# A change to a kernel

A Trainium2 kernel in raw Bass. Each change is traced through the code before it is run; then its result is given, and at the end why.

## The inputs

From the reference program:

~~~python
D_MODEL = 1024
BATCH = 1
SEQ = 256
DEPTH = 2
CTX_LEN = 256
GRID_W = 64
N_MIXERS = 2
N_LAYERS_A = (DEPTH + 1) // 2
N_LAYERS_B = DEPTH // 2
BRANCH_WIDTH = D_MODEL
DA_HEAD_DIM = 64
DA_HEADS = BRANCH_WIDTH // (2 * DA_HEAD_DIM)
DA_QK_WIDTH = DA_HEADS * 2 * DA_HEAD_DIM
DA_IN_WIDTH = 2 * DA_QK_WIDTH + 2 * BRANCH_WIDTH
GQ_HEAD_DIM = 128
GQ_HEADS = BRANCH_WIDTH // GQ_HEAD_DIM
GQ_KV_HEADS = 2
GQ_Q_WIDTH = GQ_HEADS * GQ_HEAD_DIM
GQ_KV_WIDTH = GQ_KV_HEADS * GQ_HEAD_DIM
GQ_IN_WIDTH = GQ_Q_WIDTH + 2 * GQ_KV_WIDTH + BRANCH_WIDTH
ROPE_THETA = 10000.0
Q_BLOCK = 128
NORM_EPS = 1e-6
DEPTH_2 = 1
CHUNK = 64
HEAD_DIM = 64
MIX_WIDTH = D_MODEL
A_WIDTH = MIX_WIDTH // 2
B_WIDTH = MIX_WIDTH - A_WIDTH
A_HEADS = A_WIDTH // HEAD_DIM
B_HEADS = B_WIDTH // HEAD_DIM
KV_LATENT = 128
IDX_HEADS = 4
IDX_DIM = 32
TOPK_MAX = 256
NUM_BUCKETS = 32
MAX_DISTANCE = 128
ROPE_BASE = 10000.0
RMS_EPS = 1e-6
GN_EPS = 1e-5
IN_WIDTH = sum(IN_SIZES)
_drawn_inputs = setup_inputs
def setup_inputs(seed=0):
    out = dict(first_inputs(seed))
    for name, value in second_inputs(seed + 1).items():
        if name != "x":
            out[name + "_2"] = value
    return out
def setup_inputs(seed=0):
    import zlib
    import numpy as np
    out = dict(_drawn_inputs(seed))
    spreads = {}
    factors = {'b_qk_g': 3.729,
     'q_norm_w_2': 8.0,
     'k_norm_w_2': 8.0,
     'kv_norm_w_2': 8.0,
     'rel_bias_2': 14.674,
     'ret_gn_w_2': 103.063,
     'ret_gn_b_2': 93.225,
     'norm2_w_2': 13.773}
    for name, (base, spread) in spreads.items():
        noise = np.random.default_rng([zlib.crc32(name.encode()), seed]).standard_normal(out[name].shape)
        drawn = base * np.exp(spread * noise) if base else spread * noise
        out[name] = __import__('jax').numpy.asarray(drawn.astype(out[name].dtype))
    for name, factor in factors.items():
        out[name] = (out[name] * factor).astype(out[name].dtype)
    return out
~~~

## The kernel

This version passes the check below. Parts that the changes do not touch are left out, as marked.

~~~python
import math
from contextlib import ExitStack
import concourse.bass as bass
from concourse import mybir
F32 = mybir.dt.float32
F32R = mybir.dt.float32r
ALU = mybir.AluOpType
ACTF = mybir.ActivationFunctionType
AX_X = mybir.AxisListType.X
P = 128
D = 1024
KT = D // P
XT = 2
NT = 4
COLS = 512
HALF_KT = 4
RING = 3
RAW = 6
HEADS = 8
# ... lines 20 to 29 left out
C_SILU, C_PRE, C_ADAB, C_KV, C_SUB, N_COLS = 0, 16, 32, 80, 81, 82
FIRST, SECOND = range(HALF_KT), range(HALF_KT, KT)
class Sequence:
    def __init__(self, moved):
        self.moved, self.count, self.last = moved, {}, None
    def note(self, ins, sem):
        self.count[sem.name] = self.count.get(sem.name, 0) + 1
        self.last = (sem, self.count[sem.name])
    def freed(self, ins, name):
        self.last = self.moved(name)
# ... lines 40 to 48 left out
def loads_plan():
    def both(stage, c):
        return [(stage, c, h) for h in range(2)]
    plan = []
    for c in range(8):
        plan += both("in0", c)
        for t in range(NT):
            if (c, t) in BESIDE_IN0:
# ... lines 57 to 62 stand in the diff
            if stage == "in1" and c < 2:
                plan += both("ada1", 4 + c)
    for j in range(FFN_STEPS):
        plan += [("gu", j, 0), ("gu", j, 1)]
        if j > 0:
            plan.append(("down", j - 1, 0))
    plan.append(("down", FFN_STEPS - 1, 0))
    return plan
GEMM_CHUNKS = {"ada0": 4, "in0": 8, "ada0g": 2, "ada1": 6, "out0": 2, "in1": 5, "out1": 2, "in2": 6, "out2": 2}
def sparse_keys(t):
    return (t + 1) * P
def gemm_tiles(stage, chunk):
    if stage.startswith("ada"):
        return [0]
    if stage == "out0":
# ... lines 78 to 83 left out
STEPS0 = [(n // HEADS + XT * light, n % HEADS) for n in range(XT * HEADS) for light in range(2)]
TILES0 = [0, 2, 1, 3]
FEATURE_TILES = {"turn_o0": TILES0, "turn_o1": [0, 1], "turn_o2": [0, 1], "norm2": [0, 1], "norm3": [0, 1]}
BY_TILE = [(0, 0), (1, 0), (0, 1), (1, 1)]
# ... lines 88 to 93 stand in the diff
RESTS_BESIDE1 = {5: 0, 6: 1, 7: 0, 9: 1, 10: 0, 13: 1, 15: 0}
GATED_BESIDE1 = {4: (3, 0), 8: (3, 1), 11: (4, 0), 15: (4, 1)}
def banks_plan():
    order = {b: [] for b in range(8)}
    place = {}
    def put(name, bank):
        place[name] = (bank, len(order[bank]))
        order[bank].append(name)
# ... lines 102 to 109 left out
    def norm(stage, ks=range(KT)):
        for k in ks:
            put((stage, k), 2 + k % 4)
    def to_feature(stage, tiles):
        for n, t in enumerate(tiles):
# ... lines 115 to 121 left out
    for i, (s, n) in enumerate([(0, 0), (0, 1), (1, 0), (1, 1), (0, 2), (1, 2), (0, 3), (1, 3)]):
# ... lines 123 to 162 left out
    for pair in range(HALF_KT):
# ... lines 164 to 221 left out
    for j in range(FFN_STEPS):
        for t in range(XT):
            put(("gu", j, t), 4 + (t if j > 1 else j))
            put(("turn_h", j, t), 6 + t)
    return place
# ... lines 227 to 233 stand in the diff
    with ctx:
        def sb(name, shape, dt=F32):
            return ctx.enter_context(nc.sbuf_tensor(name, shape, dt))
        def sem(name):
            return ctx.enter_context(nc.semaphore(name))
        with ExitStack() as parts:
            rest_k = parts.enter_context(nc.sbuf_tensor("rest_k", [P, HEADS, NT * P], F32R))
            act_hi = parts.enter_context(nc.sbuf_tensor("act_hi", [P, KT, NT * P], F32R))
            act_lo = parts.enter_context(nc.sbuf_tensor("act_lo", [P, KT, NT * P], F32R))
            w_lo = parts.enter_context(nc.sbuf_tensor("w_lo", [P, RAW, 2048], F32R))
            parts.enter_context(nc.sbuf_tensor("w_hi_place", [P, RING, 2048], F32R))
            round_q = parts.enter_context(nc.sbuf_tensor("round_q", [P, HEADS, NT * P], F32R))
            round_k = parts.enter_context(nc.sbuf_tensor("round_k", [P, HEADS, NT * P], F32R))
            round_v = parts.enter_context(nc.sbuf_tensor("round_v", [P, NT, D], F32R))
            rest_q = parts.enter_context(nc.sbuf_tensor("rest_q", [P, NT * HEADS, P], F32R))
# ... lines 249 to 251 left out
        raw = sb("raw", [P, RAW, 2048])
# ... lines 253 to 320 left out
        psum = ctx.enter_context(nc.psum_tensor("psum", [P, 8, COLS], F32))
        toep_dram = nc.dram_tensor("toep_scratch", (HEADS, COLS), F32, kind="Internal").ap()
        landed = [sem(f"raw_landed{i}") for i in range(RAW)]
# ... lines 324 to 326 left out
        full = [sem(f"bank{b}_full") for b in range(8)]
# ... lines 328 to 354 left out
        s_qc, s_qx, s_again = sem("context_features_rounded"), sem("x_features_rounded"), sem("x_and_ctx_again")
        s_rot0, s_rest0 = sem("x_features_rotated"), sem("x_features_rest")
        s_idle, s_blockhi, s_blocklo = sem("idle_operands_ready"), sem("first_blocks_rounded"), sem("first_blocks_rest")
        s_hi0, s_f0, s_lo0 = sem("first_hi_ready"), sem("first_features_copied"), sem("first_lo_ready")
# ... lines 359 to 364 stand in the diff
            return gate0[:, s, c * COLS:(c + 1) * COLS]
        def mod_rows(l, c):
            if l == 0:
                return mrow[:, c * COLS:(c + 1) * COLS]
# ... lines 369 to 375 left out
        ss_post = {("out0", t): 12 + 2 * t for t in range(NT)}
        ss_post.update({("out1", t): 20 + 2 * t for t in range(XT)})
        ss_lat, ss_ka = 24, 26
        def half_src(stage, c, h):
            rows = slice(h * HALF_KT * P, (h + 1) * HALF_KT * P)
            def cut(w, lo, n):
                return w[rows, lo:lo + n].rearrange("(k p) n -> p k n", p=P)
            if stage == "ada0g":
# ... lines 384 to 390 left out
            if stage in ("out0", "out1"):
# ... lines 392 to 401 left out
        def half_size(key):
            stage, c, _ = key
            return HALF_KT * IN2[c][1] if stage == "in2" else 2048
        def half_width(key):
            stage, c, _ = key
            return IN2[c][1] if stage == "in2" else D if stage == "down" else COLS
        def as_blocks(g, buf, at):
            key = halves[g]
# ... lines 410 to 422 left out
        def split_parts(g):
            key = halves[g]
            at, size = load_no[key] % RAW, half_size(key)
            if key not in ASIDE:
                return [(w_hi[:, slots[g], 0:size], raw[:, at, 0:size], w_lo[:, at, 0:size])]
            parts = []
            for i, buf in enumerate((act_hi, act_lo)):
                r = slice(i * 1024, (i + 1) * 1024)
                parts.append((buf[:, HALF_KT:KT, XT * P:], raw[:, at, r].rearrange("p (k n) -> p k n", k=HALF_KT),
                              w_lo[:, at, r].rearrange("p (k n) -> p k n", k=HALF_KT)))
            return parts
        def raw_view(n):
            return raw[:, n % RAW, 0:half_size(loads[n])].rearrange("p (k n) -> p k n", n=half_width(loads[n]))
        ada0_bufs = [buf.rearrange("p (q k n) -> p q k n", q=2, k=HALF_KT)[:, q]
                     for buf in (act_hi_f32[:], kT[:].rearrange("p h n -> p (h n)"),
# ... lines 438 to 441 left out
        for g, (stage, c, h) in enumerate(halves):
# ... lines 443 to 445 left out
            elif h == 0:
                firsts += 1
                released[g] = (s_wused, firsts)
            else:
                key = (stage, c, 1) if stage == "gu" else (stage, c, gemm_tiles(stage, c)[-1])
                b, n = place[key]
                released[g] = (full[b], n + 1)
        slots, slot_free, last_in, in_ring = [], [], {}, 0
        for g, key in enumerate(halves):
            slots.append(RING if key in ASIDE else in_ring % RING)
            in_ring += key not in ASIDE
            last = last_in.get(slots[g])
            b, n = place[("in1", 2, NT - 1)]
            slot_free.append(released[last] if last is not None else (full[b], n + 1) if key in ASIDE else None)
            last_in[slots[g]] = g
        landed_at, n_landed = {}, [0] * RAW
        for n, (stage, c, h) in enumerate(loads):
            n_landed[n % RAW] += 32 if stage == "gu" else 16
# ... lines 464 to 470 stand in the diff
            elif h == 0:
                firsts += 1
                emptied[n] = (s_adaused, firsts)
            else:
                b, at = place[(stage, c, 0)]
                emptied[n] = (full[b], at + 1)
# ... lines 477 to 479 left out
        for key, width in ([(("norm0", t), 1) for t in range(NT)]
# ... lines 481 to 487 left out
                           + [(("gn", t), 8) for t in range(XT)] + [(("norm3", t), 1) for t in range(XT)]):
            pow_at[key] = (len(pows), n, width)
            pows.append((n, width))
            n += width
# ... lines 492 to 497 stand in the diff
            def load(dst, src, s):
                sp.dma_start(dst, src).then_inc(s, 16)
            def stream(n):
                if n >= RAW:
                    sp.wait_ge(*emptied[n - RAW])
                dst = raw_view(n)
                parts = half_src(*loads[n])
                if len(parts) == 1:
                    sp.dma_start(dst, parts[0]).then_inc(landed[n % RAW], 16)
                else:
                    for i, part in enumerate(parts):
                        sp.dma_start(dst[:, :, i * FFN_COLS:(i + 1) * FFN_COLS], part).then_inc(landed[n % RAW], 16)
            def modulation(c):
                for h in range(2):
# ... lines 512 to 517 stand in the diff
            modulation(0)
            stream(0)
            for t in range(XT):
                load(xs[:, XT + t, :], a["ctx"][0, t * P:(t + 1) * P, :], s_ctxin)
# ... lines 522 to 525 left out
            for n in range(2, RAW):
                stream(n)
            for n in range(RAW, len(loads)):
                if loads[n] == ("ada1", 1, 0):
                    b, at = place[("ada0", 1, 0)]
# ... lines 531 to 536 stand in the diff
                    for t in range(NT):
                        src = a["x"] if t < XT else a["ctx"]
                        load(xs[:, t, :], src[0, (t % XT) * P:(t % XT + 1) * P, :], s_again)
                    load(k_flat[:, 0:D], a["ada_b"][0, 2 * D:3 * D].partition_broadcast(P), s_par1)
# ... lines 541 to 543 left out
                if loads[n] == ("out1", 0, 0):
                    sp.wait_ge(s_res, NT)
                    load(gain2, a["norm1_w_2"][0].partition_broadcast(P), s_gain2)
                if loads[n] == ("gu", 0, 0):
                    b, at = place[("ret_s", HEADS - 1)]
                    sp.wait_ge(full[b], at + 1)
                    load(gain3, a["norm2_w_2"][0].partition_broadcast(P), s_gain3)
                if loads[n] == ("in2", 0, 0):
                    b, at = place[("pv1", XT * HEADS - 1)]
                    sp.wait_ge(full[b], at + 1)
                    load(onehot, a["k_onehot"], s_onehot)
                if loads[n] == ("in2", 3, 0):
                    b, at = place[("bias",)]
                    sp.wait_ge(free[b], at + 1)
                    sp.dma_start(toep_dram, toep).then_inc(s_toepw, 16)
                if loads[n] == ("in2", 5, 0):
                    sp.wait_ge(s_xn, xn_base["norm2"] + XT)
                    load(decay, a["k_decay"], s_par2)
                    sp.wait_ge(s_toepw, 16)
# ... lines 563 to 568 left out
            for t in range(XT):
                for c in range(2):
                    r = slice(c * COLS, (c + 1) * COLS)
                    sp.wait_ge(s_outr, 2 * t + c + 1)
                    sp.dma_start(out[0, t * P:(t + 1) * P, r], xs[:, t, r]).then_inc(s_store, 16)
            sp.wait_ge(s_store, 32 * XT)
        def bank_full(name):
            return full[place[name][0]]
        def bank_free(name):
            return free[place[name][0]]
        def finished(name):
            b, n = place[name]
            return full[b], n + 1
# ... lines 582 to 584 left out
        def tile_cols(t, n=1):
            return slice(t * P, (t + n) * P)
        def features1(stage, k):
            return sc[:, 4 + k % 4, 0:XT * P] if stage == "norm1" else v_flat[:, 2048 + XT * P * (k % 4):2048 + XT * P * (k % 4 + 1)]
# ... lines 589 to 599 stand in the diff
            n = 2 * (2 * c + s)
            return [round_q[:, n + i, :] for i in range(2)]
        def query_rstd(p):
            t, h = divmod(p, HEADS)
            n0 = pow_at[("qk1", h // 4, t)][1] + h % 4
            return rstd[:, n0:n0 + 1]
        def queries1(h, t):
            return [round_q[:, h, tile_cols(XT * rest + t)] for rest in range(2)]
        def keys1(h, cols1):
            return [round_k[:, h, cols1], round_v[:, h, COLS + cols1.start:COLS + cols1.stop]]
        def turned1(c, t):
            if c < 2:
                return [b for b in queries1(slice(4 * c, 4 * c + 4), t)] + [float(P) ** -0.5]
            return keys1(slice(0, 2), tile_cols(t)) + [1.0]
# ... lines 614 to 621 left out
        for stage, count in (("turn_o0", 8), ("norm1", 8), ("norm1c", 8), ("turn_o1", 4), ("norm2", 4),
                             ("turn_o2", 4), ("norm3", 4), ("hidden", 2 * FFN_STEPS)):
# ... lines 624 to 626 left out
        act_of = {"in0": "norm0", "out0": "turn_o0", "in1": "norm1", "out1": "turn_o1", "in2": "norm2",
# ... lines 628 to 644 left out
        def _(pe):
            def begin(name):
                b, n = place[name]
                if n:
                    pe.wait_ge(free[b], n)
                return psum[:, b, :]
            def act_ready(stage, c, t, k):
                src = act_of[stage]
# ... lines 653 to 659 left out
                elif src in act_base:
                    if t == 0:
                        pe.wait_ge(s_act, act_base[src] + k + 1)
                elif k % HALF_KT == 0:
                    pe.wait_ge(*moved((src, t, k // HALF_KT)))
            def gemm_unit(stage, c, t, ks=range(KT)):
# ... lines 666 to 669 left out
                for k in ks:
# ... lines 671 to 675 left out
                    hi, lo = hi_block(g0 + h, kk), lo_block(g0 + h, kk)
                    if stage == "in0" and c in BY_FEATURES:
# ... lines 678 to 682 left out
                        elif k == KT - 1:
                            mm.then_inc(bank_full(name), 1)
# ... lines 685 to 691 left out
                    if k == HALF_KT - 1 and t == (gemm_tiles(stage, c)[-1] if stage != "gu" else XT - 1):
# ... lines 693 to 713 left out
            def mod_columns(l, c):
                rows = mod_rows(l, c)
# ... lines 716 to 722 left out
            def gate_row(l, s, c):
# ... lines 724 to 731 left out
                hi, lo = gate_parts(s, c)
                pe.matmul(o, ones[:], hi, start=True, stop=False)
                pe.matmul(o, ones[:], lo, start=False, stop=True).then_inc(bank_full(name), 1)
            def norm(stage, ks=range(KT)):
# ... lines 736 to 749 left out
                for k in ks:
# ... lines 751 to 753 left out
                    mm.then_inc(bank_full((stage, k)), 1)
            def norm_tile(stage, t):
                pe.wait_ge(s_xn, xn_base[stage] + t + 1)
                for h in range(2):
# ... lines 758 to 761 left out
                    mm.then_inc(bank_full((stage, t, h)), 1)
            def to_feature(stage, tiles, src, parts=(0, 1)):
                for t in tiles:
                    pe.wait_ge(s_tok, tok_base[stage] + feature_no(stage, t) + 1)
                    for h in parts:
# ... lines 767 to 771 left out
                        mm.then_inc(bank_full((stage, t, h)), 1)
            def turn(name, blocks=4):
# ... lines 774 to 777 left out
                mm.then_inc(bank_full(name), 1)
            def turn_probs(name, src, blocks):
# ... lines 780 to 782 left out
                mm.then_inc(bank_full(name), 1)
# ... lines 784 to 791 left out
            pe.transpose(o[:, 0:16], vecs[0:16, :], ident[0:16, 0:16]).then_inc(bank_full(("silu",)), 1)
            stay_awake(1, 6)
            pe.wait_ge(s_cst, 1)
            def norm0_part(n, s):
# ... lines 796 to 801 left out
                mm.then_inc(bank_full(name), 1)
# ... lines 803 to 807 left out
            pe.transpose(o[:, 0:N_COLS], vecs[0:N_COLS, :], ident[0:N_COLS, 0:N_COLS]).then_inc(bank_full(("cols",)), 1)
# ... lines 809 to 832 left out
                        gemm_unit("in0", 0, t, ks=range(2 * n, 2 * n + 2))
            for t in range(XT):
                gemm_unit("in0", 0, t, ks=range(6, KT))
            def scores0(p):
# ... lines 837 to 851 stand in the diff
                    gemm_unit("in0", c, t, ks=range(KT) if c else range(6, KT))
                if (c, t) in BESIDE_IN0:
                    for h in range(2):
                        ada_half(*BESIDE_IN0[(c, t)], h)
                if (c, t) in COLUMNS_IN0:
                    mod_columns(1, COLUMNS_IN0[(c, t)])
                if (c, t) == (5, 2):
                    pe.wait_ge(s_rest0, len(units0))
                    scores0(0)
                    scores0(1)
            def values0(p):
                t, h = STEPS0[p]
                blocks = NT if t < XT else XT
                pe.wait_ge(*moved(("t0", p)))
                o = begin(("pv0", p))
# ... lines 867 to 870 left out
                mm.then_inc(bank_full(("pv0", p)), 1)
            for p in range(NT * HEADS):
                pe.wait_ge(s_comb, p + 1)
                turn_probs(("t0", p), sc[:, 4 + p % 2, :], XT if STEPS0[p][0] >= XT else NT)
# ... lines 875 to 921 left out
            def scores1(p):
# ... lines 923 to 928 left out
                pe.matmul(o, q_lo, k_hi, start=False, stop=True).then_inc(bank_full(("s1", p)), 1)
# ... lines 930 to 978 left out
            def index_dots(t):
                for i in range(4):
                    rows = slice(32 * i, 32 * i + 32)
# ... lines 982 to 1031 left out
            def scores2(t, *steps):
# ... lines 1033 to 1035 left out
                for p, e in o:
                    rows = slice(64 * e, 64 * e + 64)
# ... lines 1038 to 1116 left out
            def down(j, tiles=range(XT)):
# ... lines 1118 to 1120 left out
                for t in tiles:
                    pe.wait_ge(*moved(("turn_h", j, t)))
                    for c in range(2):
                        w = slice(c * COLS, (c + 1) * COLS)
                        o = down_out[(t, c)]
                        for i in range(2):
                            k = 2 * (j % 2) + i
                            x_hi, x_lo = act_hi[:, k, tile_cols(XT + t)], act_lo[:, k, tile_cols(XT + t)]
                            hi, lo = hi_columns(g, i, c), lo_block(g, i)[:, w]
# ... lines 1130 to 1153 left out
        def _(act):
            seq = Sequence(moved)
            done_halves = [0]
            def split_through(g):
                while done_halves[0] <= min(g, len(halves) - 1):
                    n = done_halves[0]
                    at, size = load_no[halves[n]], half_size(halves[n])
# ... lines 1161 to 1163 left out
                    for hi, weights, _ in split_parts(n):
                        ins = act.activation(hi, weights, ACTF.Copy)
# ... lines 1166 to 1176 left out
            def square_sum(name, src, dst_junk, accum=None):
                act.wait_ge(*seq.last)
                if accum is None:
                    ins = act.activation(dst_junk, src, ACTF.Square)
                else:
                    ins = act.activation(dst_junk, src, ACTF.Square, accum_out=accum)
                assert seq.count.get(s_sq.name, 0) == sq_no[name], name
                seq.note(ins.then_inc(s_sq, 1), s_sq)
            def first_hi(n, s):
# ... lines 1186 to 1188 left out
                tokens = tile_cols(XT * s, XT)
                for i, k in enumerate((2 * n, 2 * n + 1)):
                    ps = psum[:, place[name][0], tile_cols(XT * i, XT)]
                    scale, bias = mod[:, 0, 0, k, s:s + 1], mod[:, 0, 1, k, s:s + 1]
                    seq.note(act.activation(act_hi[:, k, tokens], ps, ACTF.Identity, scale=scale, bias=bias).then_inc(s_hi0, 1), s_hi0)
# ... lines 1194 to 1198 left out
            def round_block(h, kk):
                g, at = h, load_no[halves[h]]
                act.wait_ge(landed[at % RAW], landed_at[at])
                hi, weights = (part[:, kk * COLS:(kk + 1) * COLS] for part in split_parts(g)[0][0:2])
                done = s_whi if kk == HALF_KT - 1 else s_blockhi
                seq.note(act.activation(hi, weights, ACTF.Copy).then_inc(done, 1), done)
                if kk == HALF_KT - 1:
                    done_halves[0] += 1
            def to_feature(stage, tiles, parts=(0, 1)):
                for t in tiles:
                    act.wait_ge(*finished(features_used(stage, t)))
                    for h in parts:
                        act.wait_ge(*finished((stage, t, h)))
                        ps = psum[:, place[(stage, t, h)][0], :].rearrange("p (k n) -> p k n", k=HALF_KT)
                        dst = act_hi[:, h * HALF_KT:(h + 1) * HALF_KT, tile_cols(t)]
                        if stage == "turn_o0":
                            ins = act.activation(dst, ps, ACTF.Identity, scale=cols[:, C_SUB:C_SUB + 1], bias=zero[:])
                        else:
                            ins = act.activation(dst, ps, ACTF.Copy)
                        seq.note(ins.then_inc(s_h, 1), s_h)
            def move(dst, name, n=COLS, scale=1.0, wait_for=None):
# ... lines 1220 to 1222 left out
                src = psum[0:dst.shape[0], place[name][0], 0:n]
                if len(dst.shape) == 3:
                    src = src.rearrange("p (k n) -> p k n", k=dst.shape[1])
                seq.freed(act.activation(dst, src, ACTF.Copy, scale=scale).then_inc(bank_free(name), 1), name)
            def tanh_half(dst, name, n=COLS):
                act.wait_ge(*finished(name))
                seq.note(act.activation(dst, psum[:, place[name][0], 0:n], ACTF.Tanh, scale=0.5).then_inc(s_tanh, 1), s_tanh)
            def load(dst, src, s):
                act.dma_start(dst, src).then_inc(s, 16)
# ... lines 1232 to 1236 left out
            seq.note(act.activation(silu_t[:, 1, :], silu_t[:, 0, :], ACTF.Tanh, scale=0.5).then_inc(s_silu, 1), s_silu)
# ... lines 1238 to 1265 left out
            round_block(1, 3)
            move(mod_rows(0, 3), ("ada0", 3, 0))
            first_hi(3, 0)
# ... lines 1269 to 1284 stand in the diff
                    act.wait_ge(s_summed, 2)
                if 1 <= n <= len(units0):
                    round_x(n - 1)
                if 0 <= n < len(units0):
# ... lines 1289 to 1295 left out
            def exp0(p):
                t = STEPS0[p][0]
# ... lines 1298 to 1301 left out
                for s in range(2):
                    b = place[("s0", p, s)][0]
                    seq.freed(act.activation(sc[:, 2 * (p % 2) + s, 0:n], psum[:, b, 0:n], ACTF.Exp,
                                                 bias=nmax[:, p % 2, s:s + 1], accum_out=rsum[:, p % 2, s:s + 1]).then_inc(bank_free(("s0", p, s)), 1), ("s0", p, s))
            def out0(p):
                t, h = STEPS0[p]
# ... lines 1308 to 1311 left out
                seq.note(act.activation(vecs[:], psum[:, place[("pv0", p)][0], 0:P], ACTF.Square, scale=r,
# ... lines 1313 to 1331 left out
            seq.note(act.activation(lam_s[:, 2:4], lam_s[:, 0:2], ACTF.Exp).then_inc(s_lamout, 1), s_lamout)
# ... lines 1333 to 1348 left out
            def out_unit(stage, c, t):
# ... lines 1350 to 1352 left out
                if c == 0:
                    seq.note(act.activation(y_tok[:, t, 0:COLS], ps, ACTF.Copy).then_inc(s_a, 1), s_a)
                act.wait_ge(*seq.last)
                n0 = ss_post[(stage, t)]
                ins = act.activation(zbuf[:, NT - 1, 0:COLS] if c else sc[:, 7, :], ps, ACTF.Square, accum_out=ss[:, n0 + c:n0 + c + 1])
                if c == 0:
                    seq.freed(ins.then_inc(bank_free(name), 1), name)
                else:
                    seq.note(ins.then_inc(s_psq, 1), s_psq)
# ... lines 1362 to 1365 left out
            def norm_square(stage, t, at):
                act.wait_ge(s_res, at + 1)
# ... lines 1368 to 1373 left out
            def modulated1(stage, k):
# ... lines 1375 to 1381 left out
                scale, bias = mod[:, 1, 0, k, s:s + 1], mod[:, 1, 1, k, s:s + 1]
# ... lines 1383 to 1388 left out
                ins = act.activation(features1(stage, k), ps, ACTF.Identity, scale=scale, bias=bias)
# ... lines 1390 to 1410 left out
            def move_turned1(name):
                _, c, t = name
                hi, _, scale = turned1(c, t)
# ... lines 1414 to 1451 left out
            def round_piece(i):
# ... lines 1453 to 1459 left out
                ins = act.activation(hi, weights, ACTF.Copy)
# ... lines 1461 to 1513 left out
            def latent_parts(t):
# ... lines 1515 to 1517 left out
                seq.note(act.activation(cT[:, tile_cols(t)], tp[:, 0:P], ACTF.Copy,
                                         scale=cols[:, C_KV:C_KV + 1]).then_inc(s_a, 1), s_a)
                seq.note(act.activation(iqT[:, tile_cols(t)], tp[:, P:2 * P], ACTF.Copy).then_inc(s_a, 1), s_a)
                seq.freed(act.activation(ikT[:, tile_cols(t)], tp[:, 2 * P:3 * P], ACTF.Copy).then_inc(bank_free(nm), 1), nm)
            def index_relus(t):
                for i in range(4):
# ... lines 1524 to 1526 left out
                    seq.freed(act.activation(relus[:, t, i, 0:n], psum[:, place[nm][0], 0:n], ACTF.Relu,
                                             scale=32.0 ** -0.5).then_inc(bank_free(nm), 1), nm)
# ... lines 1529 to 1633 left out
        def _(pool):
# ... lines 1635 to 1660 left out
        def _(dve):
            seq = Sequence(moved)
            done_halves = [0]
            def split_through(g):
                while done_halves[0] <= min(g, len(halves) - 1):
                    n = done_halves[0]
                    dve.wait_ge(s_whi, n + 1)
                    for hi, weights, rest in split_parts(n):
                        ins = dve.tensor_tensor(rest, weights, hi.bitcast(F32), ALU.subtract)
# ... lines 1670 to 1680 left out
            def split_piece(i):
                n = done_halves[0]
                parts = split_parts(n)
# ... lines 1684 to 1689 left out
                ins = dve.tensor_tensor(rest, weights, hi.bitcast(F32), ALU.subtract)
# ... lines 1691 to 1716 left out
            def to_feature(stage, tiles, parts=(0, 1)):
                for t in tiles:
                    dve.wait_ge(*finished(features_used(stage, t)))
                    for h in parts:
# ... lines 1721 to 1724 left out
                        lo, hi = act_lo[:, r, tile_cols(t)], act_hi[:, r, tile_cols(t)].bitcast(F32)
                        if stage == "turn_o0":
                            ins = dve.scalar_tensor_tensor(out=lo, in0=ps, scalar=cols[:, C_SUB:C_SUB + 1], in1=hi,
                                                           op0=ALU.mult, op1=ALU.subtract)
                        else:
                            ins = dve.tensor_tensor(lo, ps, hi, ALU.subtract)
                        seq.freed(ins.then_inc(bank_free(name), 1), name)
            def rope(src, table, heads, half, dst, src_name=None, on_done=None):
# ... lines 1733 to 1745 left out
                ins = dve.tensor_tensor(tb[:, :, 1, :], x[:, :, 0, :], sins[1], ALU.mult)
# ... lines 1747 to 1775 left out
            seq.freed(dve.tensor_copy(cols[:, 16:N_COLS], psum[:, place[("cols",)][0], 16:N_COLS]).then_inc(bank_free(("cols",)), 1), ("cols",))
# ... lines 1777 to 1779 left out
            def mod_sums(l, c):
# ... lines 1781 to 1787 left out
                seq.freed(dve.tensor_tensor(mod[:, l, 1 - w, r], ps, b, ALU.add).then_inc(bank_free(nm), 1), nm)
# ... lines 1789 to 1794 left out
            def first_sums(n):
# ... lines 1796 to 1799 left out
                for w in range(2):
                    b0 = C_ADAB + KT * w + 2 * n
                    b = cols[:, b0:b0 + 2].unsqueeze(2).broadcast_to((P, 2, 2))
                    ins = dve.tensor_tensor(mod[:, 0, 1 - w, r], ps[:, 2 * w:2 * w + 2], b, ALU.add)
                    if w:
                        seq.freed(ins.then_inc(bank_free(nm), 1), nm)
                    else:
                        seq.note(ins.then_inc(s_v, 1), s_v)
# ... lines 1808 to 1811 left out
            def first_lo(n, s):
                name = ("norm0", s, n)
                tokens = tile_cols(XT * s, XT)
                dve.wait_ge(*seq.last)
                for i, k in enumerate((2 * n, 2 * n + 1)):
                    if i:
                        dve.wait_ge(s_hi0, feature0_no(s, k) + 1)
                        seq.freed(dve.tensor_scalar(sc[:, 4 + k % 4, tokens], psum[:, place[name][0], tile_cols(XT * i, XT)],
                                                    mod[:, 0, 0, k, s:s + 1], mod[:, 0, 1, k, s:s + 1], ALU.mult, ALU.add)
                                  .then_inc(bank_free(name), 1), name)
# ... lines 1822 to 1824 left out
                    seq.note(dve.tensor_tensor(act_lo[:, k, tokens], sc[:, 4 + k % 4, tokens], act_hi[:, k, tokens].bitcast(F32),
                                               ALU.subtract).then_inc(s_lo0, 1), s_lo0)
            def split_block(h, kk):
# ... lines 1828 to 1834 left out
                seq.note(dve.tensor_tensor(rest, weights, hi.bitcast(F32), ALU.subtract).then_inc(done, 1), done)
# ... lines 1836 to 1854 left out
            split_block(1, 3)
            first_sums(3)
            first_lo(3, 0)
            first_lo(3, 1)
# ... lines 1859 to 1869 stand in the diff
                x = psum[:, place[name][0], 0:XT * P]
                ta, tb = sc[:, 3, 0:XT * P], sc[:, 4, 0:XT * P]
                dve.wait_ge(*seq.last)
                seq.note(dve.tensor_tensor(ta, x, rope_cos, ALU.mult).then_inc(s_v, 1), s_v)
# ... lines 1874 to 1887 stand in the diff
                    rotate0(n)
                if 1 <= n <= len(units0):
                    rest_x(n - 1)
                if (c, t) in COLUMNS_IN0:
                    mod_sums(1, COLUMNS_IN0[(c, t)])
            def gate_block(c, s, k):
                h, kk = divmod(k, HALF_KT)
                if kk == 0 and not s:
                    if c:
                        n = load_no[("ada0g", c, h)]
                        dve.wait_ge(landed[n % RAW], landed_at[n])
                    elif not h:
                        dve.wait_ge(s_gatein, 32)
                w = raw_view(load_no[("ada0g", c, h)])[:, kk, :] if c else gate_place[h][:, kk, :]
                value, total = cols[:, 8 * s + k:8 * s + k + 1], gate_sum(s, c)
                dve.wait_ge(*seq.last)
                if k:
                    ins = dve.scalar_tensor_tensor(out=total, in0=w, scalar=value, in1=total, op0=ALU.mult, op1=ALU.add)
                else:
                    ins = dve.tensor_scalar(total, w, value, None, ALU.mult)
                done = s_summed if k == KT - 1 else s_v
                seq.note(ins.then_inc(done, 1), done)
            def unit_in0(c, t):
# ... lines 1911 to 1913 left out
                for chunk, k in SUMMED_IN0.get((c, t), ()):
# ... lines 1915 to 1932 left out
            seq.note(dve.tensor_scalar(neg_lambda, lam_s[:, 3:4], LAMBDA_INIT, lam_s[:, 2:3], ALU.subtract,
                                        ALU.subtract).then_inc(s_v, 1), s_v)
            def max0(p):
                n = XT * P if STEPS0[p][0] >= XT else NT * P
                dve.wait_ge(*finished(("s0", p, 0)))
                dve.wait_ge(*finished(("s0", p, 1)))
                b = place[("s0", p, 0)][0]
                seq.note(dve.tensor_reduce(nmax[:, p % 2, :], psum[:, b:b + 2, 0:n], AX_X, ALU.max, negate=True).then_inc(s_mx, 1), s_mx)
            def comb0(p):
                n = XT * P if STEPS0[p][0] >= XT else NT * P
                dve.wait_ge(*moved(("s0", p, 0)))
                dve.wait_ge(*moved(("s0", p, 1)))
# ... lines 1945 to 1956 left out
            def gate_z(dst, name):
                dve.wait_ge(s_tanh, n_tanh[0] + 1)
                n_tanh[0] += 1
                seq.freed(dve.scalar_tensor_tensor(out=dst, in0=dst, scalar=1.0, in1=psum[:, place[name][0], :],
                                                       op0=ALU.add, op1=ALU.mult).then_inc(bank_free(name), 1), name)
            n_tanh = [0]
            def sub_mean(t):
                dve.wait_ge(s_hsq, STEPS0.index((t, HEADS - 1)) + 1)
                n0 = 32 + 8 * t
                mean_power(("sub", t), ss[:, n0:n0 + 8], 8, 1.0 / P)
            def gated(t, heads=range(HEADS)):
                dve.wait_ge(*moved(("pv0", STEPS0.index((t, HEADS - 1)))))
# ... lines 1969 to 2012 left out
            for c in range(2):
                for s in range(2):
                    hi, lo = gate_parts(s, c)
# ... lines 2016 to 2110 left out
            def turned_rest1(n):
                name = ("turn1", *units1[n])
                c, t = units1[n]
                hi, lo, scale = turned1(c, t)
# ... lines 2115 to 2122 left out
            def rotate1(c, t):
                n, w = unit_no[(c, t)], 4 if c < 2 else 2
                name = ("in1", c, t)
                key = ("qk1", c, t)
# ... lines 2127 to 2519 left out
    rows, cols = tok // 64, tok % 64
# ... lines 2521 to 2525 left out
    half = 32
# ... lines 2527 to 2549 left out
def kernel(**inputs):
# ... lines 2551 to 2559 left out
    for key, v in arrays.items():
        args[key[3:]] = nc.dram_tensor(key, v.shape, mybir.dt.from_np(v.dtype), kind="ExternalInput").ap()
# ... lines 2562 to 2565 left out
~~~

## The check

Each version is built for the chip and then run in the instruction-level simulator with its race detector on. The run must end, and the outputs must be finite and agree with the reference within bounds. A version can fail by a data race, a semaphore race, a deadlock, NaN or inf, wrong values, a read of memory that it has not written, or a refusal by the build. The simulator fills memory that was never written with NaN and refuses most reads of bytes that still belong to an earlier tile.

## Change 1, to the kernel above

~~~diff
--- before.py
+++ after.py
@@ -57,6 +57,8 @@
                 plan += both(*BESIDE_IN0[(c, t)])
         if c == 4:
             plan += both("ada0g", 1)
+        elif c == 6:
+            plan.append(("doubled", 0, 0))
     for stage, chunks in (("out0", 2), ("in1", 5), ("out1", 2), ("in2", 6), ("out2", 2)):
         for c in range(chunks):
             plan += both(stage, c)
@@ -88,6 +90,7 @@
 ASIDE = {("out1", 1, 1), ("in2", 1, 1), ("in2", 3, 1), ("out2", 0, 0), ("gu", 0, 0), ("down", 0, 0)}
 BESIDE_ATTENTION0 = {p: (6 + p // 16, (p // 4) % NT, [range(0, 1), range(1, 4), range(4, 5), range(5, 8)][p % 4])
                      for p in range(NT * HEADS)}
+DOUBLED_BEFORE = {("out0", 0, 0): range(2, 4), ("out0", 0, 1): range(4, 9), ("out0", 1, 0): range(9, 16)}
 SPLITS_BESIDE0 = [4, 14, 18, 30]
 RESTS_BESIDE0 = {5: 0, 7: 1, 15: 0, 17: 1, 19: 0, 27: 1}
 ROUND_BESIDE1 = {1: 0, 2: 1, 4: 0, 5: 1, 8: 0, 9: 1}
@@ -227,7 +230,7 @@
 def block_kernel(nc, a, out):
     loads = loads_plan()
     load_no = {key: n for n, key in enumerate(loads)}
-    halves = [key for key in loads if not key[0].startswith("ada")]
+    halves = [key for key in loads if not key[0].startswith("ada") and key[0] != "doubled"]
     half_no = {key: g for g, key in enumerate(halves)}
     place = banks_plan()
     ctx = ExitStack()
@@ -359,6 +362,7 @@
         s_res, s_yret = sem("residual_ready"), sem("retention_head_done")
         s_sumused, s_summed, s_sumsplit = sem("summed_half_used"), sem("gate_sum_ready"), sem("gate_sum_split")
         s_gatein = sem("first_gate_chunk_in")
+        s_doubled = [sem(f"doubled_queries{i}") for i in range(2)]
         N_CIN, N_VEC, N_LATE = 3, 4, 9
         mrow1g = gate0[:, 0, :]
         def gate_sum(s, c):
@@ -464,7 +468,10 @@
             landed_at[n] = n_landed[n % RAW]
         emptied, firsts = {}, 0
         for n, (stage, c, h) in enumerate(loads):
-            if stage == "ada0g":
+            if stage == "doubled":
+                b, at = place[("s0", NT * HEADS - 1, 1)]
+                emptied[n] = (full[b], at + 1)
+            elif stage == "ada0g":
                 emptied[n] = (s_sumused, h + 1)
             elif not stage.startswith("ada"):
                 emptied[n] = released[half_no[(stage, c, h)]]
@@ -492,6 +499,9 @@
         assert n <= 128
         def bank(name, n=COLS):
             return psum[:, place[name][0], 0:n]
+        LOW, HIGH = slice(0, 64), slice(64, P)
+        doubled_at = load_no[("doubled", 0, 0)] % RAW
+        doubled = w_lo[:, doubled_at, :].rearrange("p (s r i n) -> p s r i n", s=2, r=4, i=2)
         block = ctx.enter_context(nc.Block())
         @block.sync
         def _(sp):
@@ -512,6 +522,20 @@
                     n = 2 * c + h
                     for w, src in enumerate(half_src("ada0", c, h)):
                         sp.dma_start(ada0_bufs[n][:, :, w * 2 * P:(w + 1) * 2 * P], src).then_inc(ada0_landed[n], 16)
+            def doubled_queries(pair):
+                t, h = STEPS0[2 * pair]
+                if pair == 0:
+                    sp.wait_ge(s_rest0, HEADS)
+                elif pair >= 2:
+                    b, at = place[("s0", 2 * pair - 3, 1)]
+                    sp.wait_ge(full[b], at + 1)
+                r = slice(2 * (pair % 2), 2 * (pair % 2) + 2)
+                tokens = round_q[:, h, :].rearrange("p (s t n) -> p s t n", s=2, t=XT)[:, :, t, :].bitcast(F32)
+                rests = rest_q[:, 2 * pair:2 * pair + 2, :].bitcast(F32)
+                for s, own in enumerate((LOW, HIGH)):
+                    for half in (LOW, HIGH):
+                        sp.dma_start(doubled[half, s, r, 0, :].bitcast(F32), tokens[own]).then_inc(s_doubled[pair % 2], 16)
+                        sp.dma_start(doubled[half, s, r, 1, :].bitcast(F32), rests[own]).then_inc(s_doubled[pair % 2], 16)
             load(silu_t[0:8, 0, :], a["c"].rearrange("a (k p) -> (a k) p", p=P), s_cin)
             load(silu_t[8:16, 0, :], a["c_ctx"].rearrange("(k p) -> k p", p=P), s_cin)
             load(ident[:], a["k_ident"], s_cin)
@@ -531,6 +555,13 @@
                     sp.wait_ge(full[b], at + 1)
                     for h in range(2):
                         load(gate_place[h], half_src("ada0g", 0, h)[0], s_gatein)
+                if loads[n][0] == "doubled":
+                    sp.wait_ge(*emptied[n - RAW])
+                    for pair in range(2):
+                        doubled_queries(pair)
+                    continue
+                for pair in DOUBLED_BEFORE.get(loads[n], ()):
+                    doubled_queries(pair)
                 if loads[n] == ("out0", 1, 0):
                     b, at = place[("s0", NT * HEADS - 1, 1)]
                     sp.wait_ge(full[b], at + 1)
@@ -589,11 +620,14 @@
         units0 = [(c, t) for c in BY_FEATURES for t in range(NT)]
         rest_steps = rest_q[:].rearrange("p (t h s) n -> p t h s n", t=XT, h=HEADS)
         rope_cos, rope_sin = sc[:, 0, 0:XT * P], sc[:, 0, XT * P:]
+        def by_tile(features):
+            return features.rearrange("p (t n) -> p t n", t=XT)
         def features0(n, s):
             h, tokens = n % HEADS, tile_cols(XT * s, XT)
             if n < HEADS:
-                return round_q[:, h, tokens].rearrange("p (t n) -> p t n", t=XT), rest_steps[:, :, h, s, :], 0.125
-            return [buf[:, h, tokens].rearrange("p (t n) -> p t n", t=XT) for buf in (round_k, rest_k)] + [1.0]
+                return [(slice(0, P), by_tile(round_q[:, h, tokens]), rest_steps[:, :, h, s, :])], 0.125
+            return [(own, by_tile(buf[own, h, tokens]), by_tile(buf[other, h, tokens]))
+                    for buf, own, other in ((round_k, LOW, HIGH), (rest_k, HIGH, LOW))], 1.0
         def rotated0(n):
             return sc[:, 1, XT * P * (n % 2):XT * P * (n % 2 + 1)]
         def gate_parts(s, c):
@@ -837,15 +871,13 @@
                 t, h = STEPS0[p]
                 keys = slice(0, NT * P) if t < XT else slice(XT * P, NT * P)
                 n = keys.stop - keys.start
-                o = [begin(("s0", p, s)) for s in range(2)]
-                for i in range(3):
-                    for s in range(2):
-                        rows = slice(64 * s, 64 * s + 64)
-                        q = rest_q[rows, p, :] if i == 2 else round_q[rows, h, tile_cols(t)]
-                        k = (rest_k if i == 1 else round_k)[rows, h, keys]
-                        mm = pe.matmul(o[s][:, 0:n], q, k, start=(i == 0), stop=(i == 2))
-                        if i == 2:
-                            mm.then_inc(bank_full(("s0", p, s)), 1)
+                pe.wait_ge(s_doubled[p // 2 % 2], 128 * (p // 4 + 1))
+                for s in range(2):
+                    o = begin(("s0", p, s))
+                    k = (round_k, rest_k)[s][:, h, keys]
+                    for i in range(2):
+                        mm = pe.matmul(o[:, 0:n], doubled[:, s, p % 4, i, :], k, start=(i == 0), stop=(i == 1))
+                    mm.then_inc(bank_full(("s0", p, s)), 1)
             units = [(c, t) for c in range(6) for t in range(NT)]
             for n, (c, t) in enumerate(units):
                 if n >= XT:
@@ -1269,16 +1301,18 @@
             first_hi(3, 1)
             split_through(2)
             def round_x(n):
-                dst, _, scale = features0(n, 0)
+                parts, scale = features0(n, 0)
                 act.wait_ge(s_rot0, n + 1)
-                src = rotated0(n).rearrange("p (t n) -> p t n", t=XT)
-                seq.note(act.activation(dst, src, ACTF.Copy, scale=scale).then_inc(s_qx, 1), s_qx)
+                for own, dst, _ in parts:
+                    ins = act.activation(dst, by_tile(rotated0(n)[own]), ACTF.Copy, scale=scale)
+                seq.note(ins.then_inc(s_qx, 1), s_qx)
             def round_context(n):
-                dst, _, scale = features0(n, 1)
+                parts, scale = features0(n, 1)
                 name = ("in0", *units0[n])
                 act.wait_ge(*finished(name))
-                src = psum[:, place[name][0], XT * P:].rearrange("p (t n) -> p t n", t=XT)
-                seq.note(act.activation(dst, src, ACTF.Copy, scale=scale).then_inc(s_qc, 1), s_qc)
+                for own, dst, _ in parts:
+                    ins = act.activation(dst, by_tile(psum[own, place[name][0], XT * P:]), ACTF.Copy, scale=scale)
+                seq.note(ins.then_inc(s_qc, 1), s_qc)
             def unit0(c, t):
                 n = (c - BY_FEATURES[0]) * NT + t
                 if n == HEADS:
@@ -1859,11 +1893,12 @@
             split_through(2)
             dve.wait_ge(s_par, 16)
             def rest_x(n):
-                hi, lo, scale = features0(n, 0)
+                parts, scale = features0(n, 0)
                 dve.wait_ge(s_qx, n + 1)
-                src = rotated0(n).rearrange("p (t n) -> p t n", t=XT)
-                seq.note(dve.scalar_tensor_tensor(out=lo, in0=src, scalar=scale, in1=hi.bitcast(F32), op0=ALU.mult,
-                                                  op1=ALU.subtract).then_inc(s_rest0, 1), s_rest0)
+                for own, hi, lo in parts:
+                    ins = dve.scalar_tensor_tensor(out=lo, in0=by_tile(rotated0(n)[own]), scalar=scale, in1=hi.bitcast(F32),
+                                                   op0=ALU.mult, op1=ALU.subtract)
+                seq.note(ins.then_inc(s_rest0, 1), s_rest0)
             def rotate0(n):
                 name = ("in0", *units0[n])
                 dve.wait_ge(s_qc, n + 1)
@@ -1874,14 +1909,15 @@
                 for q in range(4):
                     to, at = slice(32 * q, 32 * q + 32), slice(32 * (q ^ 1), 32 * (q ^ 1) + 32)
                     seq.note(dve.tensor_tensor(tb[to], x[at], rope_sin[at], ALU.mult).then_inc(s_v, 1), s_v)
-                hi, lo, scale = features0(n, 1)
-                context = psum[:, place[name][0], XT * P:].rearrange("p (t n) -> p t n", t=XT)
+                parts, scale = features0(n, 1)
                 dve.wait_ge(*seq.last)
                 if n >= 2:
                     dve.wait_ge(s_qx, n - 1)
                 seq.note(dve.tensor_tensor(rotated0(n), ta, tb, ALU.add).then_inc(s_rot0, 1), s_rot0)
-                seq.freed(dve.scalar_tensor_tensor(out=lo, in0=context, scalar=scale, in1=hi.bitcast(F32), op0=ALU.mult,
-                                                   op1=ALU.subtract).then_inc(bank_free(name), 1), name)
+                for own, hi, lo in parts:
+                    ins = dve.scalar_tensor_tensor(out=lo, in0=by_tile(psum[own, place[name][0], XT * P:]), scalar=scale,
+                                                   in1=hi.bitcast(F32), op0=ALU.mult, op1=ALU.subtract)
+                seq.freed(ins.then_inc(bank_free(name), 1), name)
             def unit0(c, t):
                 n = (c - BY_FEATURES[0]) * NT + t
                 if 0 <= n < len(units0):
~~~

### Trace

1. The diff, hunk by hunk.
- `loads_plan`: one new entry `("doubled", 0, 0)` after chunk 6 of in0.
- `DOUBLED_BEFORE`: spreads query pairs 2..15 over three loads of out0.
- `halves`: the new entry is excluded.
- `s_doubled`: two new semaphores.
- `emptied`: a branch for the new entry, on the last score of attention 0.
- `doubled`: a view of `w_lo[:, doubled_at, :]`, with `LOW` and `HIGH`.
- SP: `doubled_queries(pair)`, eight SBUF-to-SBUF DMAs.
- SP loop: the new entry takes its own path and ends with `continue`.
- `features0`: returns a list of parts; `round_k` and `rest_k` change layout.
- `scores0`: two matmuls per score instead of three.
- ACT `round_x`, `round_context` and DVE `rest_x`, `rotate0`: loops over the parts.

2. Shapes of the view. One `w_lo` slot has 2048 columns; `s=2, r=4, i=2` leaves n = 128. `doubled[half, s, r, 0, :]` with a two-wide `r` is [64, 2, 128]. The source `tokens[own]` comes from `round_q[:, h, :]` viewed as (s=2, t=2, n=128) with t fixed, so [64, 2, 128]. `rests[own]` is [64, 2, 128] as well. The shapes agree.

3. Does the pairing agree with the steps? `STEPS0` gives p = 2n as (n // 8, n % 8) and p = 2n + 1 as the same with t + 2. For pair 0: t = 0, h = 0, and the two `s` entries of `tokens` are tiles 0 and 2, which are p = 0 and p = 1. For pair 15: n = 15, t = 1, h = 7, tiles 1 and 3, p = 30 and 31. `rest_q[2 * pair : 2 * pair + 2]` matches the "(t h s)" order of `rest_steps`. The slots `r = 2 * (pair % 2)` onward match `p % 4`.

4. Is the score arithmetic right? For `round_k`, own is LOW and the rest goes to HIGH; for `rest_k`, own is HIGH and the rest goes to LOW. So `round_k` holds hi and rest of half 0, and `rest_k` holds both for half 1. `doubled[:, s, ., 0]` has q hi of half s in both 64-row halves, and `i=1` has q rest. Two 128-row matmuls give hi·hi + hi·rest + rest·hi + rest·rest, the old sum plus a tiny term. Values hold.

5. Are the new operands legal? In `rest_x` and `rotate0` the two inputs start at the same partition (0 or 64), while the output starts at the other half. Where both inputs lie in SBUF they share a quadrant. The Trainium skill's Vector page concerns inputs in different quadrants, which does not occur here. `rope_sin` in `rotate0` already sends results from one quadrant to another. This closes.

6. Counts on `s_doubled`. Each pair makes 2 * 2 * 2 = 8 DMAs, 128 in all. `scores0` waits for `128 * (p // 4 + 1)` on `s_doubled[p // 2 % 2]`: p = 0 needs 128 on 0, p = 2 needs 128 on 1, p = 4 needs 256 on 0, p = 31 needs 1024 on 1, which pair 15 completes. Can pair 2's increments meet the wait for pair 0? Pair 2 waits for `("s0", 1, 1)` full first, which follows that wait on PE. The full multiple is required, so partial sums do not matter. Closed.

7. Are the sources of the copies ready? Pair 0 waits `s_rest0 >= HEADS`, the rests of the eight query units; `rest_x(n-1)` stands after `rotate0(n-1)` on DVE and itself waits on `s_qx`. The query buffers are written under those names by then. The old content of the `w_lo` slot is covered by `sp.wait_ge(*emptied[n - RAW])`, with the earlier entry of the slot already drained when entry n - 6 was streamed.

8. Does the phantom entry keep the ring's other books? The plan feeds this loop, whose lines are printed consecutively:
`n_landed[n % RAW] += 32 if stage == "gu" else 16`
`landed_at[n] = n_landed[n % RAW]`.
It runs over all of `loads`, so entry D = `("doubled", 0, 0)` adds 16 to its slot's expected count. Which DMA adds that 16 to `landed[D % RAW]`? The SP path for D is `sp.wait_ge(*emptied[n - RAW])`, then `doubled_queries(0)` and `(1)`, then `continue`. Every DMA there ends with `.then_inc(s_doubled[pair % 2], 16)`. `stream(n)`, the printed place that increments `landed[n % RAW]`, is skipped. The real count is 16 behind from D on.

9. Who waits on it next? If chunk 7 brings no `BESIDE_IN0` loads, the entries after D are in0 7 (D+1, D+2), out0 0 (D+3, D+4), out0 1 half 0 (D+5), out0 1 half 1 (D+6). The exact entry depends on that table, which is left out, but some entry D+6 exists either way. With X true increments' worth before D, `landed_at[D+6]` is X + 32, while its own DMA brings the semaphore only to X + 16. Consumers wait for the printed value, as in `act.wait_ge(landed[at % RAW], landed_at[at])` of `round_block`; `gate_block` uses the same pair for its loads. The corresponding wait inside `split_through` is on left-out lines.

10. Can a later load supply the missing 16? The next increment on that semaphore is from D+12, and `stream(D+12)` first does `sp.wait_ge(*emptied[D+6])`. For a half such as `("out0", 1, 1)`, `emptied` is `released`, which is `full[b]` at the last tile of out0 chunk 1. Those matmuls need its rounded weights, which need ACT to pass the wait of step 9. ACT waits for D+12, SP waits for PE, PE waits for ACT: a cycle. Nothing else printed touches `landed`. The excess is constant, so it is not repaired elsewhere.

11. Is anything met before it? The attention scores before out0 1 proceed by steps 6 and 7; emptying D waits for the last score, `("s0", 31, 1)`, whose pair 15 is issued before `("out0", 1, 0)`, ahead of D+6 on SP. So that wait is satisfiable. The `halves` exclusion keeps `half_no` consistent and `emptied[D]` is defined.

12. Weighing. The layout, arithmetic and `s_doubled` counts close. The one fault is the 16 counted for `doubled` but never added to `landed`, and it holds on every schedule. The forecast is a hang at the first consumer of the slot after the doubled queries, around the second half of out0 chunk 1.

Verdict before the run: it deadlocks (chance of passing: 4 in 100).

### Result

The version deadlocked.

~~~text
DeadlockException: Deadlock detected!
simulate(): machine quiescent with 43 timeline(s) still parked — deadlock:
  core 0 I-2341: parked on SemWait { wait: SyncWait { sync_type: semaphore, id: 115, ant_name: Some("w_lo_ready"), wait_mode: sem_ge_imm, wait_value: Some(20), wait_reg: None }, receive_overhead_ns: 29 }
  core 0 I-292: parked on SemWait { wait: SyncWait { sync_type: semaphore, id: 116, ant_name: Some("w_first_half_used"), wait_mode: sem_ge_imm, wait_value: Some(10), wait_reg: None }, receive_overhead_ns: 0 }
  core 0 I-5741: parked on SemWait { wait: SyncWait { sync_type: semaphore, id: 100, ant_name: Some("raw_landed0"), wait_mode: sem_ge_imm, wait_value: Some(96), wait_reg: None }, receive_overhead_ns: 4 }
  core 0 I-6583: parked on SemWait { wait: SyncWait { sync_type: semaphore, id: 160, ant_name: Some("mean_ready"), wait_mode: sem_ge_imm, wait_value: Some(9), wait_reg: None }, receive_overhead_ns: 35 }
  core 0 I-6585: parked on DeviceAcquir
~~~

## Trying a fix

Steps 8 to 10 found it: `raw_landed0` is awaited at 96, their X + 32 with X = 64, while the DMAs supply only 80. `w_lo_ready` at 20 and `w_first_half_used` at 10 likely complete the cycle. The plan must not count `doubled`.

~~~diff
--- before.py
+++ after.py
@@ -465,5 +465,5 @@
         landed_at, n_landed = {}, [0] * RAW
         for n, (stage, c, h) in enumerate(loads):
-            n_landed[n % RAW] += 32 if stage == "gu" else 16
+            n_landed[n % RAW] += 32 if stage == "gu" else 0 if stage == "doubled" else 16
             landed_at[n] = n_landed[n % RAW]
         emptied, firsts = {}, 0
~~~

The wait at 96 becomes 80, which the slot's true loads reach, and every later target on `raw_landed0` falls by the same 16. No buffer moves and no other semaphore changes. The remaining risk is a second fault behind the hang: a later reuse of the `w_lo` slot, `round_q` or `rest_q` on left-out lines, or the bounds on the outputs. The scores were already past, so this weighs lightly. Chance of passing: 83 in 100.

The patched version passed the check.

The run confirms that leaving `doubled` out of the count cures the hang; it does not test the patched version on a chip. No overlap and no part of the change is given up. "The plan must not count `doubled`" is too strong: adding 16 to the slot's `landed` semaphore on the SP path of that entry would also balance the count. X = 64 rests on the left-out `BESIDE_IN0`; the sum agrees with the message.

## Why change 1 failed

The rule comes from the code: the increments that a wait counts on must be issued without needing that wait to pass. Before the change, the entries of `loads` took the `stream(n)` path, whose DMAs increment `landed`, so plan and semaphore agreed. The loop's own call of `stream(n)` for entries from `RAW` on stands on left-out lines. A chip would hang as well, since the next increment of that semaphore stands behind the wait.

The trace in hindsight. The forecast was right, and steps 8 to 10 decided it. One clause is false, without effect on the forecast: step 5 says the outputs start at the other half, which holds for the key units only; for `n < HEADS` inputs and outputs alike start at partition 0. Step 9 left chunk 7's loads open because `BESIDE_IN0` is left out; the message fits its assumption, with the doubled entry at 24 and the starved load at 30, `("out0", 1, 1)`. Step 10 named the refill at D+12, load 36; the waits suggest that SP stops one load earlier, at 35, which closes the same cycle. The patched version settles, for the simulator, the score values, operand legality and `s_doubled` counts of steps 2 to 7.

To carry over. When an entry is added to a load list that also drives precomputed semaphore targets, check that its own issue path increments the semaphore by as much as the targets count for it, which may be nothing, and recount the target of the next load in the same slot.
